# A change to a kernel

A Trainium2 kernel in Tile for eight cores. Each change is traced through the code before it is run; then its result is given, and at the end why.

## The inputs

From the reference program:

~~~python
D_MODEL = 1024
BATCH = 1
SEQ = 2048
DEPTH = 1
CTX_LEN = 256
GRID_W = 64
MIX_WIDTH = D_MODEL
CONV_WIDTH = MIX_WIDTH // 2
RG_WIDTH = MIX_WIDTH - CONV_WIDTH
CONV_K = 31
CONV_PAD = (CONV_K - 1) // 2
RG_CONV_K = 4
RG_PAD_L = RG_CONV_K // 2
RG_PAD_R = RG_CONV_K - 1 - RG_PAD_L
RG_HEADS = 8
RG_HEAD_DIM = RG_WIDTH // RG_HEADS
RG_C = 8.0
FFN_DIM = ((11 * D_MODEL // 4 + 127) // 128) * 128
FFN_CONV_K = 3
N_MOD = 6
LN_EPS = 1e-5
DEEPNORM_ALPHA = (2.0 * DEPTH) ** 0.25
DEEPNORM_BETA = (8.0 * DEPTH) ** -0.25
COL_CONV_GATE = CONV_WIDTH
COL_RG_X = 2 * CONV_WIDTH
COL_RG_GATE = 2 * CONV_WIDTH + RG_WIDTH
IN_COLS = 2 * CONV_WIDTH + 2 * RG_WIDTH
kernel_name = "hybrid_conformer_rglru_dit_trunk"
~~~

The reference program's inputs, by name, type and shape, before any split over the cores:

~~~text
x: bfloat16 [1, 2048, 1024]
c: bfloat16 [1, 1024]
ctx: bfloat16 [1, 256, 1024]
c_ctx: bfloat16 [1024]
w_ada: bfloat16 [1, 1024, 6144]
b_ada: bfloat16 [1, 6144]
w_in: bfloat16 [1, 1024, 2048]
conv_w: bfloat16 [1, 31, 512]
conv_b: bfloat16 [1, 512]
conv_ln_g: bfloat16 [1, 512]
conv_ln_b: bfloat16 [1, 512]
rg_conv_w: bfloat16 [1, 4, 512]
rg_conv_b: bfloat16 [1, 512]
rg_wa: bfloat16 [1, 2, 8, 64, 64]
rg_ba: bfloat16 [1, 2, 512]
rg_wx: bfloat16 [1, 2, 8, 64, 64]
rg_bx: bfloat16 [1, 2, 512]
rg_lambda: bfloat16 [1, 2, 512]
w_out: bfloat16 [1, 1024, 1024]
ln1_g: bfloat16 [1, 1024]
ln1_b: bfloat16 [1, 1024]
ffn_up: bfloat16 [1, 1024, 5632]
ffn_dw: bfloat16 [1, 3, 3, 5632]
ffn_dw_b: bfloat16 [1, 5632]
ffn_down: bfloat16 [1, 2816, 1024]
ln2_g: bfloat16 [1, 1024]
ln2_b: bfloat16 [1, 1024]
~~~

## The kernel

This version passes the check below. Parts that the changes do not touch are left out, as marked.

~~~python
from concourse import bass, mybir
from concourse.masks import make_identity
BF = mybir.dt.bfloat16
F32 = mybir.dt.float32
A = mybir.ActivationFunctionType
O = mybir.AluOpType
E = mybir.EngineType
G = [list(range(8))]
ALPHA = 2.0 ** 0.25
EPS = 1e-5
DBG = None
def input_shard_spec():
    s8 = ("core_a", "core_b", "hbm")
    return {
        "x": (None, s8, None),
        "ctx": (None, s8, None),
        "conv_w": (None, None, s8),
        "conv_b": (None, s8),
        "rg_conv_w": (None, None, s8),
        "rg_conv_b": (None, s8),
        "rg_wa": (None, None, s8, None, None),
        "rg_ba": (None, None, s8),
# ... lines 23 to 26 left out
def kernel(tc, ins, outs):
    nc = tc.nc
    with tc.manual_schedule(engines={E.PE, E.Activation, E.DVE, E.Pool}):
        body(tc, nc, ins, outs[0])
def body(tc, nc, ins, out):
    def dbg(name, ap):
        if DBG is None:
            return
        d = nc.dram_tensor(name, list(ap.shape), ap.dtype)
        nc.sync.dma_start(out=d[tuple(slice(None) for _ in ap.shape)], in_=ap)
        DBG.append(name)
    def xchg(dst, items):
        with tc.collective(replica_groups=G, shared_outs=[dst], sems=1) as cc:
            (r,) = cc.sems
            tot = 0
            for o, i, form, pat, sizes in items:
                tot += cc.remote_dma_broadcast_einops(o, i, remote_sem=r, sizes=sizes, **{form: pat})
            cc.wait_inc(r, tot, acquire=[dst])
    def a2a(dst, o, i):
        xchg(dst, [(o, i, "rearrange", "R p S c -> S p R c", None)])
    def gather(dst, o, i):
        xchg(dst, [(o, i, "repeat", "R p f -> S p R f", None)])
# ... lines 49 to 53 left out
    ):
        def bank(i, dt=F32, shape=None):
            return pp.tile(shape or [128, 512], dt, name=f"pb{i}", tag=f"pb{i}")
        def hold(ap):
            nc.vector.memset(ap, 0.0)
        ident = cp.tile([128, 128], BF, name="ident")
        make_identity(nc, ident[:])
        eps = cp.tile([128, 1], F32, name="eps")
        nc.vector.memset(eps[:], EPS)
        ones_bd = cp.tile([128, 128], BF, name="ones_bd")
# ... lines 64 to 66 left out
        id64 = cp.tile([128, 64], BF, name="id64")
        nc.vector.tensor_tensor(id64[:], ident[:, 0:64], ident[:, 64:128], O.add)
        id32 = cp.tile([128, 32], BF, name="id32")
        nc.vector.tensor_tensor(id32[:], id64[:, 0:32], id64[:, 32:64], O.add)
        WU = cp.tile([128, 8, 704], BF, name="WU")
        DW = cp.tile([128, 6, 9, 32], BF, name="DW")
        DWB = cp.tile([128, 4, 6], F32, name="DWB")
        P3c = cp.tile([128, 32], F32, name="P3c")
        A2 = cp.tile([128, 8, 4], F32, name="A2")
        A2f = A2[:].rearrange("p r b -> p (r b)")
        LT = cp.tile([128, 2, 1024], BF, name="LT")
        LTd = cp.tile([128, 2, 512], BF, name="LTd")
        h2s = cp.tile([128, 2, 8, 128], BF, name="h2s")
        xr1 = cp.tile([128, 2, 1024], BF, name="xr1")
        A2b = cp.tile([128, 32], BF, name="A2b")
        junk = cp.tile([128, 1], F32, name="junk")
        def warm(func):
            nc.scalar.activation(junk[:], eps[:], func)
        with tc.sbuf_pool(name="mix", bufs=1) as mp:
            cin = mp.tile([128, 2, 8], BF, name="cin")
# ... lines 87 to 89 left out
            wadaA = mp.tile([128, 8, 256], BF, name="wadaA")
            nc.sync.dma_start(out=wadaA[:], in_=wada_src[:, :, bass.ds(pid * 256, 256)])
            PbA = mp.tile([2, 128], BF, name="PbA")
# ... lines 93 to 95 left out
            x_sb = mp.tile([128, 2, 1024], BF, name="x_sb", tag="x_sb")
# ... lines 97 to 101 left out
            ctx_sb = mp.tile([32, 1024], BF, name="ctx_sb")
            nc.scalar.dma_start(out=ctx_sb[:], in_=ins["ctx"][0])
            warm(A.Silu)
            win = [mp.tile([128, 8, 512], BF, name=f"win{i}", tag=f"win{i}") for i in range(4)]
            win_src = ins["w_in"][0].rearrange("(k p) n -> p k n", p=128)
            def load_win(i, n):
                c0 = 256 * n
                nc.sync.dma_start(
                    out=win[i][:, :, c0 : c0 + 256], in_=win_src[:, :, 512 * i + c0 : 512 * i + c0 + 256]
                )
            load_win(2, 0)
            P1 = mp.tile([40, 128], BF, name="P1")
# ... lines 114 to 116 left out
            nc.gpsimd.dma_start(out=P1d[37:38], in_=ins["rg_ba"][:])
            nc.gpsimd.dma_start(out=P1d[38:39], in_=ins["rg_bx"][:])
            nc.gpsimd.dma_start(out=P1d[39:40], in_=ins["rg_lambda"][:])
            nc.gpsimd.dma_start(out=P1d[35:36], in_=ins["conv_b"][:].unsqueeze(1).to_broadcast([1, 2, 64]))
            nc.gpsimd.dma_start(out=P1d[0:31], in_=ins["conv_w"][0].unsqueeze(1).to_broadcast([31, 2, 64]))
            XL = mp.tile([128, 2056], BF, name="XL")
            XC = mp.tile([128, 264], BF, name="XC")
            nc.gpsimd.memset(XL[:, 0:2], 0.0)
            nc.gpsimd.memset(XL[:, 2048:2056], 0.0)
            nc.gpsimd.memset(XC[:, 0:2], 0.0)
            nc.gpsimd.memset(XC[:, 256:264], 0.0)
            U = mp.tile([128, 8, 158], BF, name="U")
            nc.gpsimd.memset(U[0:64, 0, 0:15], 0.0)
            nc.gpsimd.memset(U[64:128, 7, 143:158], 0.0)
            WA = mp.tile([128, 2, 128], BF, name="WA")
            nc.vector.memset(WA[:], 0.0)
            WAc = mp.tile([128, 2, 64], BF, name="WAc")
            wadaB = mp.tile([128, 8, 512], BF, name="wadaB")
            P3 = mp.tile([36, 128], BF, name="P3")
            P2 = mp.tile([9, 2, 352], BF, name="P2")
            PB = mp.tile([6, 128], BF, name="PB")
            nc.gpsimd.memset(PB[:], 0.0)
            def load_wadaB():
                hold(wadaB[:, 0, 0:512:256])
                for n in range(2):
                    c0 = 256 * n
                    nc.sync.dma_start(
                        out=wadaB[:, :, c0 : c0 + 256], in_=wada_src[:, :, bass.ds(2048 + c0 + pid * 512, 256)]
                    )
                nc.sync.dma_start(
                    out=P3[32:36, :],
                    in_=ins["b_ada"][:, bass.ds(2048 + pid * 512, 512)].rearrange("o (m n) -> (o m) n", m=4),
                )
            def load_params():
                hold(P3[0:8, 0:2])
                for i, nm in enumerate(["ln1_g", "ln1_b"]):
                    nc.sync.dma_start(out=P3[8 * i : 8 * i + 8, :], in_=ins[nm][0, :].rearrange("(k p) -> k p", p=128))
                for i, nm in enumerate(["conv_ln_g", "conv_ln_b"]):
                    nc.sync.dma_start(
                        out=P3[16 + 8 * i : 24 + 8 * i, :].rearrange("r (q c) -> r q c", q=2),
                        in_=ins[nm][0, :].rearrange("(r c) -> r c", c=64).unsqueeze(1).to_broadcast([8, 2, 64]),
                    )
                nc.sync.dma_start(
                    out=P2[:],
                    in_=ins["ffn_dw"][0].rearrange("a b (g c) -> (a b) g c", g=2)[:, :, bass.ds(pid * 352, 352)],
                )
                for g in range(2):
                    b_src = ins["ffn_dw_b"]
                    nc.sync.dma_start(
                        out=PB[3 * g : 3 * g + 2, :],
                        in_=b_src[0, bass.ds(2816 * g + pid * 352, 256)].rearrange("(i c) -> i c", c=128),
                    )
                    nc.sync.dma_start(
                        out=PB[3 * g + 2 : 3 * g + 3, 0:96], in_=b_src[:, bass.ds(2816 * g + 256 + pid * 352, 96)]
                    )
            wo_src = ins["w_out"][0].rearrange("(r p) d -> p r d", p=64)
            WO = {}
            def load_wo(i, t):
                WO[i] = mp.tile([128, 4, 1024], BF, name=f"WO{i}", tag=t)
                hold(WO[i][:, 0, 0:2])
                for q in range(2):
                    nc.sync.dma_start(out=WO[i][64 * q : 64 * q + 64], in_=wo_src[:, 4 * i : 4 * i + 4, :])
            up_src = ins["ffn_up"][0].rearrange("(k p) (g n) -> p k g n", p=128, g=2)
            def load_late():
                hold(WU[:, 0, 0:704:64])
                for g in range(2):
                    for c0, n, d0 in ((0, 256, 256 * g), (256, 64, 512 + 64 * g), (320, 32, 640 + 32 * g)):
                        nc.sync.dma_start(out=WU[:, :, d0 : d0 + n], in_=up_src[:, :, g, bass.ds(pid * 352 + c0, n)])
                hold(LT[:, :, 0])
                for i, nm in enumerate(["ln1_g", "ln1_b"]):
                    nc.sync.dma_start(out=LT[:, i, :], in_=ins[nm][:, :].to_broadcast([128, 1024]))
            cc16 = mp.tile([128, 2, 8], BF, name="cc16")
# ... lines 189 to 191 left out
            bA = mp.tile([128, 2], F32, name="bA")
# ... lines 193 to 203 left out
            a1 = mp.tile([128, 4], F32, name="a1")
            for m in range(2):
                nc.vector.tensor_scalar(a1[:, 2 * m : 2 * m + 2], a1p[:, 2 * m : 2 * m + 2], bA[:, m : m + 1], None, O.add)
            A1 = mp.tile([128, 8, 4], F32, name="A1")
# ... lines 208 to 219 left out
            xT = mp.tile([128, 8, 2, 128], BF, name="xT")
            ctxT = mp.tile([128, 8, 32], BF, name="ctxT")
# ... lines 222 to 231 left out
            hT = mp.tile([128, 8, 2, 144], BF, name="hT")
            nc.vector.tensor_scalar(A1f[:, 8:16, :], A1f[:, 8:16, :], 1.0, None, O.add)
            for k in range(8):
                o, i = hT[:, k, :, 0:128], xT[:, k]
                if k % 3 == 2:
                    nc.scalar.activation(o, i, A.Identity, scale=A1f[:, 8 + k, 0:1], bias=A1f[:, k, 0:1])
                else:
                    nc.vector.tensor_scalar(o, i, A1f[:, 8 + k, 0:1], A1f[:, k, 0:1], O.mult, O.add)
            ctm = mp.tile([128, 8, 32], BF, name="ctm")
            nc.gpsimd.tensor_tensor(ctm[:], ctxT[:], A1f[:, 8:16, 1:2].to_broadcast([128, 8, 32]), O.mult)
            for h in range(2):
                nc.gpsimd.tensor_tensor(
                    hT[:, :, h, 128:144],
                    ctm[:, :, 16 * h : 16 * h + 16],
                    A1f[:, 0:8, 1:2].to_broadcast([128, 8, 16]),
                    O.add,
                )
            for n in range(5):
                mm(bank(6 + n % 2)[:], lhsT=ident[:], rhs=x_sb[:, 0, 0:512], start=True, stop=True)
            rx = mp.tile([128, 8, 144], BF, name="rx")
            for g, (s0, n) in enumerate(((0, 3), (3, 3), (6, 2))):
                ps = bank(g)
                pv = ps[:, 0:432].rearrange("p (s c) -> p s c", s=3)
                for s in range(n):
                    w0 = 64 * (s0 + s)
                    for k in range(8):
                        for h in range(2):
                            mm(
                                pv[64 * h : 64 * h + 64, s, :],
                                lhsT=win[2][:, k, w0 : w0 + 64],
                                rhs=hT[:, k, h, :],
                                start=k == 0,
                                stop=k == 7,
                            )
                nc.scalar.copy(rx[:, s0 : s0 + n, :], pv[:, 0:n, :])
            pat = "R (h p) S c -> S p R h c"
            with tc.collective(replica_groups=G, shared_outs=[XL[:], XC[:]], sems=1) as cc:
# ... lines 269 to 282 left out
            P1c = mp.tile([128, 40], F32, name="P1c")
            nc.vector.tensor_copy(P1c[:], pt1[:, 0:40])
            CW = mp.tile([128, 2, 64], BF, name="CW")
# ... lines 286 to 290 left out
            sp = mp.tile([128, 4], F32, name="sp")
# ... lines 292 to 295 left out
            hb2 = mp.tile([128, 2], F32, name="hb2")
            nc.vector.tensor_scalar(hb2[:], P1c[:, 37:39], 0.5, None, O.mult)
            for d in range(2):
                sl = slice(64 * d, 64 * d + 64)
                nc.vector.tensor_copy(WA[sl, :, sl], WAc[sl])
            ax = mp.tile([128, 2, 1024], BF, name="ax")
            nc.vector.tensor_scalar(ax[:], x_sb[:], ALPHA, None, O.mult)
            CD = mp.tile([128, 31, 64], BF, name="CD")
            nc.vector.scalar_tensor_tensor(
                CD[:],
                id64[:].unsqueeze(1).to_broadcast([128, 31, 64]),
                0.5,
                P1c[:, 0:31].unsqueeze(2).to_broadcast([128, 31, 64]),
                O.mult,
                O.mult,
            )
            us = mp.tile([128, 8, 128], BF, name="us")
            tg = mp.tile([128, 8, 128], BF, name="tg")
            def proj_h(w, half, b):
                ps = bank(b).rearrange("p (s c) -> p s c", s=4)
                for s in range(4):
                    w0 = 64 * (4 * half + s)
                    for k in range(8):
                        for h in range(2):
                            mm(
                                ps[64 * h : 64 * h + 64, s, :],
                                lhsT=win[w][:, k, w0 : w0 + 64],
                                rhs=hT[:, k, h, 0:128],
                                start=k == 0,
                                stop=k == 7,
                            )
                return ps
            def cg(half):
                ps = proj_h(1, half, 3 + half)
                nc.scalar.activation(tg[:, 4 * half : 4 * half + 4, :], ps, A.Tanh, scale=0.5)
            def cv(half):
                ps = proj_h(0, half, 5 + half)
                sl = slice(4 * half, 4 * half + 4)
                nc.vector.scalar_tensor_tensor(us[:, sl, :], tg[:, sl, :], 1.0, ps, O.add, O.mult)
            pgate = {}
            def gate_mm(half):
                pg = bank(5 + half).rearrange("p (s c) -> p s c", s=4)
                for s in range(4):
                    w0 = 64 * (4 * half + s)
                    for k in range(8):
                        for q in range(2):
                            mm(
                                pg[64 * q : 64 * q + 64, s, :],
                                lhsT=win[3][:, k, w0 : w0 + 64],
                                rhs=hT[:, k, :, 64 * q : 64 * q + 64],
                                start=k == 0,
                                stop=k == 7,
                            )
                pgate[half] = pg
            L = 2304
            xr = mp.tile([128, L], BF, name="xr")
            ta = mp.tile([128, L], F32, name="ta")
            av = mp.tile([128, L], F32, name="av")
            u1 = mp.tile([128, L], BF, name="u1")
            hs = mp.tile([128, L], BF, name="hs")
            chunks = [(0, 256)] + [(256 + 512 * c, 512) for c in range(4)]
            A2s, TI = {}, {}
            def rg_conv(c):
                c0, n = chunks[c]
                src, t0, T = (XC, 0, 256) if c0 == 0 else (XL, c0 - 256, 2048)
                pc = bank((0, 1, 0, 1, 0)[c])
                for p in range(2):
                    f = src[:, t0 + 2 * p : t0 + 2 * p + n]
                    e = T - t0 + 2 * p
                    b = src[:, e - n : e][:, ::-1]
                    mm(pc[0:64, 0:n], lhsT=CW[:, p, :], rhs=f, start=p == 0, stop=p == 1)
                    mm(pc[64:128, 0:n], lhsT=CW[:, p, :], rhs=b, start=p == 0, stop=p == 1)
                sl = slice(c0, c0 + n)
                nc.vector.tensor_scalar(xr[:, sl], pc[:, 0:n], P1c[:, 36:37], None, O.add)
            def rg_gates(c):
                c0, n = chunks[c]
                sl = slice(c0, c0 + n)
                pa = bank((2, 3, 2, 0, 2)[c])
                px = bank((7, 4, 7, 1, 7)[c])
                mm(pa[:, 0:n], lhsT=WA[:, 0, :], rhs=xr[:, sl], start=True, stop=True)
                mm(px[:, 0:n], lhsT=WA[:, 1, :], rhs=xr[:, sl], start=True, stop=True)
                nc.scalar.activation(ta[:, sl], pa[:, 0:n], A.Tanh, scale=0.5, bias=hb2[:, 0:1])
                ti = TI[c] = mp.tile([128, 512], BF, name="ti", bufs=3)
                nc.scalar.activation(ti[:, 0:n], px[:, 0:n], A.Tanh, scale=0.5, bias=hb2[:, 1:2])
                nc.scalar.activation(av[:, sl], ta[:, sl], A.Exp, scale=sp[:, 1:2], bias=sp[:, 1:2])
                a2 = A2s[c] = mp.tile([128, 512], F32, name="a2", bufs=2)
                nc.gpsimd.tensor_tensor(a2[:, 0:n], av[:, sl], av[:, sl], O.mult)
                nc.scalar.activation(ta[:, sl], ta[:, sl], A.Tanh, scale=sp[:, 2:3], bias=sp[:, 2:3])
            def rg_u(c):
                c0, n = chunks[c]
                sl = slice(c0, c0 + n)
                nc.vector.scalar_tensor_tensor(u1[:, sl], TI[c][:, 0:n], 1.0, xr[:, sl], O.add, O.mult)
                nc.vector.scalar_tensor_tensor(ta[:, sl], A2s[c][:, 0:n], 1.0, ta[:, sl], O.add, O.mult)
            def rg_scan(c):
                c0, n = chunks[c]
                sl = slice(c0, c0 + n)
                sq = mp.tile([128, 512], BF, name="sq", bufs=5)
                nc.scalar.activation(sq[:, 0:n], ta[:, sl], A.Sqrt, scale=0.25)
                nc.vector.tensor_tensor(u1[:, sl], u1[:, sl], sq[:, 0:n], O.mult)
                init = 0.0 if c0 == 0 else hs[:, c0 - 1 : c0]
                nc.vector.tensor_tensor_scan(hs[:, sl], av[:, sl], u1[:, sl], init, O.mult, O.add)
            cps = []
            def conv_taps(k0, k1):
                if not cps:
                    cps.extend([bank(3), bank(4)])
                for k in range(k0, k1):
                    for h in range(2):
                        for q in range(2):
                            mm(
                                cps[h][64 * q : 64 * q + 64, :],
                                lhsT=CD[64 * h : 64 * h + 64, k, :],
                                rhs=U[64 * h : 64 * h + 64, :, 64 * q + k : 64 * q + k + 64],
                                start=k == 0,
                                stop=k == 30,
                            )
            pd = {}
            def ada2():
                pb = pd["A"] = bank(5, BF, [128, 1024])
                nc.tensor.transpose(pb[:, 0:36], P3[:], ident[0:36, 0:36])
                a2p = bank(6)
                for m in range(4):
                    for j in range(8):
                        mm(
                            a2p[:, m : m + 1],
                            lhsT=wadaB[:, j, 128 * m : 128 * m + 128],
                            rhs=cc16[:, 0:1, j],
                            start=j == 0,
                            stop=j == 7,
                        )
                nc.vector.tensor_copy(P3c[:], pb[:, 0:32])
                P3b = mp.tile([128, 4], F32, name="P3b")
                nc.vector.tensor_copy(P3b[:], pb[:, 32:36])
                a2c = mp.tile([128, 4], F32, name="a2c")
                nc.vector.tensor_tensor(a2c[:], a2p[:, 0:4], P3b[:], O.add)
                gather(A2[:], A2[:], a2c[:])
            G1r = mp.tile([128, 1024], BF, name="G1r")
            G2r = cp.tile([128, 1024], BF, name="G2r")
            def bcast_row(o, c0, b):
                for e in range(2):
                    pg = bank(b)
                    for k in range(4):
                        c = c0 + 4 * e + k
                        mm(
                            pg[:, 128 * k : 128 * k + 128],
                            lhsT=A2b[:, c : c + 1].to_broadcast([128, 128]),
                            rhs=ident[:],
                            start=True,
                            stop=True,
                        )
                    nc.scalar.copy(o[:, 512 * e : 512 * e + 512], pg[:])
            def fold(e, i, j):
                e.tensor_tensor(WO[i][:, j], WO[i][:, j], G1r[:], O.mult)
            DWc = cp.tile([128, 6, 10], F32, name="DWc")
            DWn = mp.tile([128, 6], F32, name="DWn")
            def dw_params():
                P2x = mp.tile([9, 2, 128], BF, name="P2x")
                nc.vector.tensor_copy(P2x[:, 0, :].rearrange("p (g c) -> p g c", g=2), P2[:, :, 256:320])
                for o in range(2):
                    nc.vector.tensor_copy(
                        P2x[:, 1, 64 * o : 64 * o + 64].rearrange("p (g c) -> p g c", g=2), P2[:, :, 320:352]
                    )
                pb = bank(7, BF, [128, 1024])
                blocks = [P2[:, 0, 0:128], P2[:, 0, 128:256], P2[:, 1, 0:128], P2[:, 1, 128:256], P2x[:, 0, :], P2x[:, 1, :]]
                for b in range(6):
                    nc.tensor.transpose(pb[:, 10 * b : 10 * b + 9], blocks[b], ident[0:9, 0:9])
                nc.tensor.transpose(pb[:, 64:70], PB[:], ident[0:6, 0:6])
                nc.vector.tensor_copy(DWc[:, :, 0:9], pb[:, 0:60].rearrange("p (b r) -> p b r", r=10)[:, :, 0:9])
                nc.vector.tensor_copy(DWn[:], pb[:, 64:70])
            cg(0)
            cg(1)
            rg_conv(0)
            load_wadaB()
            for n in range(2):
                hold(win[3][:, 0, 256 * n : 256 * n + 2])
                load_win(3, n)
            load_params()
            rg_conv(1)
            cv(0)
            rg_gates(0)
            cv(1)
            a2a(U[:], U[:, :, 15:143], us[:])
            rg_gates(1)
            rg_conv(2)
            rg_u(0)
            rg_conv(3)
            ada2()
            rg_gates(2)
            rg_u(1)
            rg_conv(4)
            gate_mm(0)
            rg_u(2)
            nc.vector.tensor_copy(U[64:128, :, 0:15], U[0:64, :, 128:143])
            nc.vector.tensor_copy(U[0:64, :, 143:158], U[64:128, :, 15:30])
            nc.vector.tensor_copy(U[0:64, 1:8, 0:15], U[64:128, 0:7, 128:143])
            nc.vector.tensor_copy(U[64:128, 0:7, 143:158], U[0:64, 1:8, 15:30])
            load_wo(2, "win2")
            load_wo(3, "win1")
            load_wo(0, "win0")
            rg_gates(3)
            nc.vector.tensor_copy(A2b[:], A2f)
            conv_taps(0, 4)
            rg_gates(4)
            bcast_row(G1r[:], 0, 6)
            conv_taps(4, 12)
            gate_mm(1)
            load_wo(1, "win3")
            conv_taps(12, 20)
            dw_params()
            conv_taps(20, 31)
            rg_u(3)
            for j in range(4):
                fold(nc.vector, 2, j)
            rg_u(4)
            for j in range(2):
                fold(nc.gpsimd, 3, j)
            warm(A.Sqrt)
            for c in range(5):
                rg_scan(c)
            yv = mp.tile([128, 8, 2, 64], BF, name="yv")
            nc.scalar.activation(
                yv[:, :, 0, :], cps[0][:].rearrange("p (s t) -> p s t", s=8), A.Identity, bias=P1c[:, 35:36]
            )
            nc.vector.tensor_scalar(
                yv[:, :, 1, :], cps[1][:].rearrange("p (s t) -> p s t", s=8), P1c[:, 35:36], None, O.add
            )
            YC = mp.tile([128, 8, 128], BF, name="YC")
            a2a(YC[:], YC[:], yv[:].rearrange("p s h t -> p s (h t)"))
            warm(A.Gelu_apprx_tanh)
            gate = mp.tile([128, 8, 128], BF, name="gate")
            for half in range(2):
                sl = slice(4 * half, 4 * half + 4)
                nc.scalar.activation(gate[:, sl, :], pgate[half], A.Gelu_apprx_tanh)
            ysq = mp.tile([128, 8, 128], BF, name="ysq")
            hsum = mp.tile([128, 8, 128], BF, name="hsum")
            fw = hs[:, 256:L].rearrange("p (b sh q t) -> p b sh q t", b=2, sh=8, q=2)
            bw = hs[:, 256:L][:, ::-1].rearrange("p (b sh q t) -> p b sh q t", b=2, sh=8, q=2)
            for b in range(2):
                ph = bank(b)
                for q in range(2):
                    mm(ph[64 * q : 64 * q + 64, :], lhsT=ident[:, 0:64], rhs=fw[:, b, :, q, :], start=True, stop=False)
                for q in range(2):
                    mm(ph[64 * q : 64 * q + 64, :], lhsT=ident[:, 64:128], rhs=bw[:, b, :, q, :], start=False, stop=True)
                nc.scalar.copy(hsum[:, 4 * b : 4 * b + 4, :], ph[:].rearrange("p (s c) -> p s c", s=4))
            YH = mp.tile([128, 8, 128], BF, name="YH")
            a2a(YH[:], YH[:], hsum[:])
            warm(A.Sqrt)
            for j in range(2, 4):
                fold(nc.vector, 3, j)
            for j in range(4):
                fold(nc.vector, 0, j)
            for j in range(4):
                fold(nc.gpsimd, 1, j)
            nc.vector.tensor_tensor(ysq[:], YC[:], YC[:], O.mult)
            st = bank(2)
            for r in range(8):
                mm(st[:, 0:128], lhsT=ones_bd[:], rhs=YC[:, r, :], start=r == 0, stop=r == 7)
            st2 = bank(7)
            for r in range(8):
                mm(st2[:, 0:128], lhsT=ones_bd[:], rhs=ysq[:, r, :], start=r == 0, stop=r == 7)
            m2 = mp.tile([128, 128], F32, name="m2")
            nc.scalar.activation(m2[:], st[:, 0:128], A.Square)
            var = mp.tile([128, 128], F32, name="var")
            nc.vector.scalar_tensor_tensor(var[:], m2[:], -1.0, st2[:, 0:128], O.mult, O.add)
            nc.scalar.activation(var[:], var[:], A.Sqrt, bias=eps[:])
            warm(A.Silu)
            rsb = mp.tile([128, 128], BF, name="rsb")
            with nc.allow_low_precision(reason="the factor multiplies a bf16 operand"):
                nc.vector.reciprocal(rsb[:], var[:])
            nm = mp.tile([128, 128], BF, name="nm")
            nc.vector.scalar_tensor_tensor(nm[:], st[:, 0:128], -1.0, rsb[:], O.mult, O.mult)
            yn = mp.tile([128, 8, 128], BF, name="yn")
            ycv = mp.tile([128, 8, 128], BF, name="ycv")
            for r0 in range(0, 8, 2):
                sl = slice(r0, r0 + 2)
                nc.vector.tensor_tensor(yn[:, sl], YC[:, sl], rsb[:].unsqueeze(1).to_broadcast([128, 2, 128]), O.mult)
                nc.vector.tensor_tensor(yn[:, sl], yn[:, sl], nm[:].unsqueeze(1).to_broadcast([128, 2, 128]), O.add)
            for r in range(8):
                nc.scalar.activation(
                    ycv[:, r, :], yn[:, r, :], A.Silu, scale=P3c[:, 16 + r : 17 + r], bias=P3c[:, 24 + r : 25 + r]
                )
            warm(A.Sqrt)
            yrg = mp.tile([128, 8, 128], BF, name="yrg")
            for half in range(2):
                sl = slice(4 * half, 4 * half + 4)
                nc.vector.tensor_tensor(yrg[:, sl], YH[:, sl], gate[:, sl], O.mult)
            dbg("ycv", ycv[:])
            dbg("yrg", yrg[:])
            t1p = [[bank(0), bank(1)], [bank(3), bank(4)]]
            for q in range(2):
                for dh in range(2):
                    mm(
                        t1p[q][dh][:],
                        lhsT=ident[:],
                        rhs=ax[:, q, 512 * dh : 512 * dh + 512],
                        start=True,
# ... lines 591 to 593 left out
            def w_out(r, last=False):
                y = yrg if r >= 8 else ycv
                for dh in range(2):
                    for q in range(2):
                        mm(
                            t1p[q][dh][:],
                            lhsT=y[64 * q : 64 * q + 64, r % 8, :],
                            rhs=WO[r // 4][64 * q : 64 * q + 64, r % 4, 512 * dh : 512 * dh + 512],
                            start=False,
                            stop=last,
                            skip_group_check=True,
                        )
            for r in range(8, 16):
                w_out(r)
            hg = cp.tile([128, 8], F32, name="hg")
            hb = cp.tile([128, 8], F32, name="hb")
            nc.vector.scalar_tensor_tensor(hg[:], A2f[:, 16:24], 1.0, P3c[:, 0:8], O.add, O.mult)
            nc.vector.scalar_tensor_tensor(hb[:], A2f[:, 16:24], 1.0, P3c[:, 8:16], O.add, O.mult)
            nc.vector.tensor_tensor(hb[:], hb[:], A2f[:, 8:16], O.add)
            load_late()
            for sg in range(4):
                for i in range(4):
                    p = 32 * ((i + sg) % 4)
                    nc.gpsimd.tensor_copy(DWB[p : p + 32, sg, :], DWn[32 * i : 32 * i + 32, :])
            for r in range(8):
                w_out(r, r == 7)
            bst = cp.tile([128, 2, 2, 6], F32, name="bst")
            mv = cp.tile([128, 2, 2], F32, name="mv")
            sd = cp.tile([128, 2, 3], F32, name="sd")
            xh = cp.tile([128, 2, 1024], BF, name="xh")
            def stats(q):
                for dh in range(2):
                    nc.vector.bn_stats(bst[:, q, dh, :], t1p[q][dh][:])
                nc.vector.bn_aggr(mv[:, q, :], bst[:, q])
                nc.scalar.activation(sd[:, q, 0:1], mv[:, q, 1:2], A.Sqrt, bias=eps[:])
            def inv(q):
                nc.vector.reciprocal(sd[:, q, 1:2], sd[:, q, 0:1])
                nc.vector.scalar_tensor_tensor(sd[:, q, 2:3], mv[:, q, 0:1], -1.0, sd[:, q, 1:2], O.mult, O.mult)
            def norm(q):
                nc.scalar.activation(xh[:, q, 512:1024], t1p[q][1][:], A.Identity, scale=sd[:, q, 1:2], bias=sd[:, q, 2:3])
                nc.vector.tensor_scalar(xh[:, q, 0:512], t1p[q][0][:], sd[:, q, 1:2], sd[:, q, 2:3], O.mult, O.add)
            def h2_out(q):
                tp = [bank((2, 6)[q] + d, BF, [128, 4, 128]) for d in ((0, 3) if q == 0 else (0, 1))]
                for k in range(8):
                    nc.tensor.transpose(tp[k // 4][:, k % 4, :], xh[:, q, 128 * k : 128 * k + 128], ident[:])
                for k in range(8):
                    o, i = h2s[:, q, k, :], tp[k // 4][:, k % 4, :]
                    if k >= 4:
                        nc.scalar.activation(o, i, A.Identity, scale=hg[:, k : k + 1], bias=hb[:, k : k + 1])
                    else:
                        nc.vector.tensor_scalar(o, i, hg[:, k : k + 1], hb[:, k : k + 1], O.mult, O.add)
            stats(0)
            inv(0)
            norm(0)
            stats(1)
            h2_out(0)
            inv(1)
            norm(1)
            h2_out(1)
        with tc.sbuf_pool(name="ffn", bufs=1) as fp:
            HH = [fp.tile([128, 8, 512], BF, name="H2", tag="H2", bufs=4) for _ in range(4)]
            order = (0, 2, 1, 3)
            H2 = {}
            def h2_gather(n):
                i = order[n]
                v = HH[n][:].rearrange("p R (k c) -> p R k c", k=8)
                H2[i] = v
                xchg(v, [(v, h2s[:, i % 2, :, 64 * (i // 2) : 64 * (i // 2) + 64], "repeat", "R p k t -> S p R k t", None)])
            h2_gather(0)
            z = [fp.tile([128, 34, 66], BF, name=f"z{b}") for b in range(5)]
            zs = fp.tile([128, 18, 66], BF, name="zs")
            for t in z:
                nc.gpsimd.memset(t[:, 0, :], 0.0)
                nc.gpsimd.memset(t[:, 33, :], 0.0)
                nc.gpsimd.memset(t[:, :, 0:1], 0.0)
# ... lines 669 to 672 left out
            for b in range(6):
# ... lines 674 to 678 left out
                )
            nc.vector.tensor_scalar(LT[:], LT[:], ALPHA, None, O.mult)
            for q in range(2):
                nc.gpsimd.tensor_tensor(xr1[:, q], xh[:, q], LT[:, 0, :], O.mult)
                nc.gpsimd.tensor_tensor(xr1[:, q], xr1[:, q], LT[:, 1, :], O.add)
            XR = fp.tile([128, 4, 512], BF, name="XR")
            for h in range(2):
# ... lines 686 to 690 left out
            act = [fp.tile([128, 8, 256], BF, name=f"act{b}") for b in range(3)]
            actR = [fp.tile([128, 8, 256], BF, name=f"actR{b}") for b in range(3)]
            WD = fp.tile([128, 3, 8, 1024], BF, name="WD")
            zero = fp.tile([128, 32], BF, name="zero")
            nc.gpsimd.memset(zero[:], 0.0)
            bcast_row(G2r[:], 24, 7)
            for n in range(8):
                mm(bank(3 + n % 2)[:], lhsT=ident[:], rhs=xh[:, 0, 0:512], start=True, stop=True)
            cnt = [0]
            def evac(o, i):
                cnt[0] += 1
                if cnt[0] % 2:
                    nc.scalar.copy(o, i)
                else:
                    nc.vector.tensor_copy(o, i)
            for n, i in enumerate(order):
                for b in range(5):
                    ps = bank((6 * n + b) % 8)
                    for k in range(8):
                        mm(
                            ps[:],
                            lhsT=WU[:, k, 128 * b : 128 * b + 128],
                            rhs=H2[i][:, :, k, :],
                            start=k == 0,
                            stop=k == 7,
                        )
                    evac(z[b][:, 1 + i : 33 : 4, 1:65], ps[:].rearrange("p (R t) -> p R t", R=8))
                ps = bank((6 * n + 5) % 8)
                for k in range(8):
                    for rg in range(2):
                        mm(
                            ps[64 * rg : 64 * rg + 64, 0:256],
                            lhsT=WU[:, k, 640:704],
                            rhs=H2[i][:, 4 * rg : 4 * rg + 4, k, :],
                            start=k == 0,
                            stop=k == 7,
                        )
                evac(zs[:, 1 + i : 17 : 4, 1:65], ps[:, 0:256].rearrange("p (R t) -> p R t", R=4))
                if n == 0:
                    for i, nm in enumerate(["ln2_g", "ln2_b"]):
                        for e in range(2):
                            nc.sync.dma_start(
                                out=LTd[64 * e : 64 * e + 64, i],
                                in_=ins[nm][:, 512 * e : 512 * e + 512].to_broadcast([64, 512]),
                            )
                if n == 1:
                    hold(WD[:, :, :, 0])
                    wd_src = ins["ffn_down"][0].rearrange("(R q) d -> q R d", R=8)
                    for b in range(3):
# ... lines 740 to 749 left out
                if n >= 2:
                    for x in range(12 * (n - 2), 12 * (n - 1)):
                        e = nc.vector if x % 3 == 0 else nc.gpsimd
                        e.tensor_tensor(WD[:, x // 8, x % 8], WD[:, x // 8, x % 8], G2r[:], O.mult)
            def tile_mm(ps, sg, i, zt, zg, db, tap, r0):
                dy, dx = divmod(tap, 3)
                p, q = 32 * ((i + sg) % 4), 32 * zg
                mm(
                    ps[sg][p : p + 32, :],
                    lhsT=DW[q : q + 32, db, tap, :],
                    rhs=zt[q : q + 32, r0 + dy : r0 + dy + 8, dx : dx + 64],
                    start=tap == 0,
                    stop=tap == 8,
                )
            def conv_block(b, b0):
                ps = [bank(b0 + i) for i in range(4)]
                for tap in range(9):
                    for sg in range(4):
                        for i in range(4):
                            tile_mm(ps, sg, i, z[b], i, b, tap, 8 * sg)
                return ps
            def conv_rest(gate, b0):
                ps = [bank(b0 + i) for i in range(4)]
                for sg in range(4):
                    p = 32 * ((3 + sg) % 4)
                    mm(ps[sg][p : p + 32, :], lhsT=zero[p : p + 32, :], rhs=z[4][p : p + 32, 0:8, 0:64], start=True, stop=True)
                for tap in range(9):
                    for sg in range(4):
                        for i in range(2):
                            tile_mm(ps, sg, i, z[4], 2 * gate + i, 4, tap, 8 * sg)
                    for sg in range(4):
                        tile_mm(ps, sg, 2, zs, 2 * (sg // 2) + gate, 5, tap, 8 * (sg % 2))
                return ps
            def gelu(pg, b, sg):
                ge = fp.tile([128, 512], BF, name="ge", bufs=6)
                nc.scalar.activation(ge[:], pg[sg][:], A.Gelu_apprx_tanh, bias=DWB[:, sg, 3 + b : 4 + b])
                return ge
            def gmul(pu, b, sg, ge):
                nc.vector.scalar_tensor_tensor(
                    act[b][:, 2 * sg : 2 * sg + 2, :].rearrange("p c t -> p (c t)"),
                    pu[sg][:],
                    DWB[:, sg, b : b + 1],
                    ge[:],
                    O.add,
                    O.mult,
                )
# ... lines 796 to 820 left out
            def finish(i, t):
                bs = fp.tile([128, 6], F32, name="bs", bufs=2)
                v2 = fp.tile([128, 8], F32, name="v2", bufs=2)
# ... lines 824 to 832 left out
                fs = fp.tile([128, 512], BF, name="fs", bufs=2)
                ft = fp.tile([128, 512], F32, name="ft", bufs=2)
# ... lines 835 to 838 left out
                FN = fp.tile([128, 8, 512], BF, name="FN", tag="H2", bufs=4)
# ... lines 840 to 854 left out
~~~

## The check

Each version is built for the chip and then run in the instruction-level simulator with its race detector on. The run must end, and the outputs must be finite and agree with the reference within bounds. A version can fail by a data race, a semaphore race, a deadlock, NaN or inf, wrong values, a read of memory that it has not written, or a refusal by the build. The simulator fills memory that was never written with NaN and refuses most reads of bytes that still belong to an earlier tile. Tile gives a tile its slot at its first write; tiles of one tag take their slots in the order in which the code first writes them, while other ready work may be reordered; a deadlock over slots is found when the kernel is built.

## Change 1, to the kernel above

~~~diff
--- before.py
+++ after.py
@@ -246,7 +246,7 @@
                     A1f[:, 0:8, 1:2].to_broadcast([128, 8, 16]),
                     O.add,
                 )
-            for n in range(5):
+            for n in range(4):
                 mm(bank(6 + n % 2)[:], lhsT=ident[:], rhs=x_sb[:, 0, 0:512], start=True, stop=True)
             rx = mp.tile([128, 8, 144], BF, name="rx")
             for g, (s0, n) in enumerate(((0, 3), (3, 3), (6, 2))):
@@ -311,9 +311,11 @@
             )
             us = mp.tile([128, 8, 128], BF, name="us")
             tg = mp.tile([128, 8, 128], BF, name="tg")
-            def proj_h(w, half, b):
+            def proj_h(w, half, b, mid=None):
                 ps = bank(b).rearrange("p (s c) -> p s c", s=4)
                 for s in range(4):
+                    if s == 2 and mid is not None:
+                        mid()
                     w0 = 64 * (4 * half + s)
                     for k in range(8):
                         for h in range(2):
@@ -328,8 +330,8 @@
             def cg(half):
                 ps = proj_h(1, half, 3 + half)
                 nc.scalar.activation(tg[:, 4 * half : 4 * half + 4, :], ps, A.Tanh, scale=0.5)
-            def cv(half):
-                ps = proj_h(0, half, 5 + half)
+            def cv(half, mid):
+                ps = proj_h(0, half, 5 + half, mid)
                 sl = slice(4 * half, 4 * half + 4)
                 nc.vector.scalar_tensor_tensor(us[:, sl, :], tg[:, sl, :], 1.0, ps, O.add, O.mult)
             pgate = {}
@@ -391,7 +393,8 @@
                 sl = slice(c0, c0 + n)
                 sq = mp.tile([128, 512], BF, name="sq", bufs=5)
                 nc.scalar.activation(sq[:, 0:n], ta[:, sl], A.Sqrt, scale=0.25)
-                nc.vector.tensor_tensor(u1[:, sl], u1[:, sl], sq[:, 0:n], O.mult)
+                e = nc.vector if c < 2 else nc.gpsimd
+                e.tensor_tensor(u1[:, sl], u1[:, sl], sq[:, 0:n], O.mult)
                 init = 0.0 if c0 == 0 else hs[:, c0 - 1 : c0]
                 nc.vector.tensor_tensor_scan(hs[:, sl], av[:, sl], u1[:, sl], init, O.mult, O.add)
             cps = []
@@ -430,9 +433,9 @@
                 gather(A2[:], A2[:], a2c[:])
             G1r = mp.tile([128, 1024], BF, name="G1r")
             G2r = cp.tile([128, 1024], BF, name="G2r")
-            def bcast_row(o, c0, b):
+            def bcast_row(o, c0, bs):
                 for e in range(2):
-                    pg = bank(b)
+                    pg = bank(bs[e])
                     for k in range(4):
                         c = c0 + 4 * e + k
                         mm(
@@ -442,7 +445,7 @@
                             start=True,
                             stop=True,
                         )
-                    nc.scalar.copy(o[:, 512 * e : 512 * e + 512], pg[:])
+                    nc.vector.tensor_copy(o[:, 512 * e : 512 * e + 512], pg[:])
             def fold(e, i, j):
                 e.tensor_tensor(WO[i][:, j], WO[i][:, j], G1r[:], O.mult)
             DWc = cp.tile([128, 6, 10], F32, name="DWc")
@@ -461,53 +464,47 @@
                 nc.tensor.transpose(pb[:, 64:70], PB[:], ident[0:6, 0:6])
                 nc.vector.tensor_copy(DWc[:, :, 0:9], pb[:, 0:60].rearrange("p (b r) -> p b r", r=10)[:, :, 0:9])
                 nc.vector.tensor_copy(DWn[:], pb[:, 64:70])
+            def u_halo():
+                nc.vector.tensor_copy(U[64:128, :, 0:15], U[0:64, :, 128:143])
+                nc.vector.tensor_copy(U[0:64, :, 143:158], U[64:128, :, 15:30])
+                nc.vector.tensor_copy(U[0:64, 1:8, 0:15], U[64:128, 0:7, 128:143])
+                nc.vector.tensor_copy(U[64:128, 0:7, 143:158], U[0:64, 1:8, 15:30])
             cg(0)
             cg(1)
             rg_conv(0)
             load_wadaB()
-            for n in range(2):
-                hold(win[3][:, 0, 256 * n : 256 * n + 2])
-                load_win(3, n)
+            hold(win[3][:, 0, 0:2])
+            load_win(3, 0)
+            rg_conv(1)
+            rg_gates(0)
+            cv(0, lambda: (rg_gates(1), rg_u(0)))
+            rg_conv(2)
+            cv(1, lambda: (rg_u(1), rg_gates(2)))
+            a2a(U[:], U[:, :, 15:143], us[:])
+            rg_conv(3)
+            gate_mm(0)
+            rg_gates(3)
+            rg_u(2)
+            rg_conv(4)
+            ada2()
+            rg_u(3)
+            rg_gates(4)
+            u_halo()
+            hold(win[3][:, 0, 256:258])
+            load_win(3, 1)
             load_params()
-            rg_conv(1)
-            cv(0)
-            rg_gates(0)
-            cv(1)
-            a2a(U[:], U[:, :, 15:143], us[:])
-            rg_gates(1)
-            rg_conv(2)
-            rg_u(0)
-            rg_conv(3)
-            ada2()
-            rg_gates(2)
-            rg_u(1)
-            rg_conv(4)
-            gate_mm(0)
-            rg_u(2)
-            nc.vector.tensor_copy(U[64:128, :, 0:15], U[0:64, :, 128:143])
-            nc.vector.tensor_copy(U[0:64, :, 143:158], U[64:128, :, 15:30])
-            nc.vector.tensor_copy(U[0:64, 1:8, 0:15], U[64:128, 0:7, 128:143])
-            nc.vector.tensor_copy(U[64:128, 0:7, 143:158], U[0:64, 1:8, 15:30])
             load_wo(2, "win2")
             load_wo(3, "win1")
             load_wo(0, "win0")
-            rg_gates(3)
+            conv_taps(0, 8)
             nc.vector.tensor_copy(A2b[:], A2f)
-            conv_taps(0, 4)
-            rg_gates(4)
-            bcast_row(G1r[:], 0, 6)
-            conv_taps(4, 12)
+            bcast_row(G1r[:], 0, (0, 1))
+            rg_u(4)
+            conv_taps(8, 16)
             gate_mm(1)
-            load_wo(1, "win3")
-            conv_taps(12, 20)
-            dw_params()
-            conv_taps(20, 31)
-            rg_u(3)
             for j in range(4):
                 fold(nc.vector, 2, j)
-            rg_u(4)
-            for j in range(2):
-                fold(nc.gpsimd, 3, j)
+            conv_taps(16, 31)
             warm(A.Sqrt)
             for c in range(5):
                 rg_scan(c)
@@ -520,6 +517,11 @@
             )
             YC = mp.tile([128, 8, 128], BF, name="YC")
             a2a(YC[:], YC[:], yv[:].rearrange("p s h t -> p s (h t)"))
+            load_wo(1, "win3")
+            for j in range(2):
+                fold(nc.gpsimd, 3, j)
+            bcast_row(G2r[:], 24, (2, 7))
+            dw_params()
             warm(A.Gelu_apprx_tanh)
             gate = mp.tile([128, 8, 128], BF, name="gate")
             for half in range(2):
@@ -540,46 +542,22 @@
             a2a(YH[:], YH[:], hsum[:])
             warm(A.Sqrt)
             for j in range(2, 4):
-                fold(nc.vector, 3, j)
+                fold(nc.gpsimd, 3, j)
             for j in range(4):
                 fold(nc.vector, 0, j)
-            for j in range(4):
-                fold(nc.gpsimd, 1, j)
             nc.vector.tensor_tensor(ysq[:], YC[:], YC[:], O.mult)
             st = bank(2)
             for r in range(8):
                 mm(st[:, 0:128], lhsT=ones_bd[:], rhs=YC[:, r, :], start=r == 0, stop=r == 7)
             st2 = bank(7)
+            for j in range(2):
+                fold(nc.vector, 1, j)
             for r in range(8):
                 mm(st2[:, 0:128], lhsT=ones_bd[:], rhs=ysq[:, r, :], start=r == 0, stop=r == 7)
-            m2 = mp.tile([128, 128], F32, name="m2")
-            nc.scalar.activation(m2[:], st[:, 0:128], A.Square)
-            var = mp.tile([128, 128], F32, name="var")
-            nc.vector.scalar_tensor_tensor(var[:], m2[:], -1.0, st2[:, 0:128], O.mult, O.add)
-            nc.scalar.activation(var[:], var[:], A.Sqrt, bias=eps[:])
-            warm(A.Silu)
-            rsb = mp.tile([128, 128], BF, name="rsb")
-            with nc.allow_low_precision(reason="the factor multiplies a bf16 operand"):
-                nc.vector.reciprocal(rsb[:], var[:])
-            nm = mp.tile([128, 128], BF, name="nm")
-            nc.vector.scalar_tensor_tensor(nm[:], st[:, 0:128], -1.0, rsb[:], O.mult, O.mult)
-            yn = mp.tile([128, 8, 128], BF, name="yn")
-            ycv = mp.tile([128, 8, 128], BF, name="ycv")
-            for r0 in range(0, 8, 2):
-                sl = slice(r0, r0 + 2)
-                nc.vector.tensor_tensor(yn[:, sl], YC[:, sl], rsb[:].unsqueeze(1).to_broadcast([128, 2, 128]), O.mult)
-                nc.vector.tensor_tensor(yn[:, sl], yn[:, sl], nm[:].unsqueeze(1).to_broadcast([128, 2, 128]), O.add)
-            for r in range(8):
-                nc.scalar.activation(
-                    ycv[:, r, :], yn[:, r, :], A.Silu, scale=P3c[:, 16 + r : 17 + r], bias=P3c[:, 24 + r : 25 + r]
-                )
-            warm(A.Sqrt)
             yrg = mp.tile([128, 8, 128], BF, name="yrg")
             for half in range(2):
                 sl = slice(4 * half, 4 * half + 4)
                 nc.vector.tensor_tensor(yrg[:, sl], YH[:, sl], gate[:, sl], O.mult)
-            dbg("ycv", ycv[:])
-            dbg("yrg", yrg[:])
             t1p = [[bank(0), bank(1)], [bank(3), bank(4)]]
             for q in range(2):
                 for dh in range(2):
@@ -605,6 +583,32 @@
                         )
             for r in range(8, 16):
                 w_out(r)
+            m2 = mp.tile([128, 128], F32, name="m2")
+            nc.scalar.activation(m2[:], st[:, 0:128], A.Square)
+            var = mp.tile([128, 128], F32, name="var")
+            nc.vector.scalar_tensor_tensor(var[:], m2[:], -1.0, st2[:, 0:128], O.mult, O.add)
+            nc.scalar.activation(var[:], var[:], A.Sqrt, bias=eps[:])
+            warm(A.Silu)
+            rsb = mp.tile([128, 128], BF, name="rsb")
+            with nc.allow_low_precision(reason="the factor multiplies a bf16 operand"):
+                nc.vector.reciprocal(rsb[:], var[:])
+            nm = mp.tile([128, 128], BF, name="nm")
+            nc.vector.scalar_tensor_tensor(nm[:], st[:, 0:128], -1.0, rsb[:], O.mult, O.mult)
+            yn = mp.tile([128, 8, 128], BF, name="yn")
+            ycv = mp.tile([128, 8, 128], BF, name="ycv")
+            for r0 in range(0, 8, 2):
+                sl = slice(r0, r0 + 2)
+                nc.vector.tensor_tensor(yn[:, sl], YC[:, sl], rsb[:].unsqueeze(1).to_broadcast([128, 2, 128]), O.mult)
+                nc.vector.tensor_tensor(yn[:, sl], yn[:, sl], nm[:].unsqueeze(1).to_broadcast([128, 2, 128]), O.add)
+            for r in range(8):
+                nc.scalar.activation(
+                    ycv[:, r, :], yn[:, r, :], A.Silu, scale=P3c[:, 16 + r : 17 + r], bias=P3c[:, 24 + r : 25 + r]
+                )
+            warm(A.Sqrt)
+            for j in range(2, 4):
+                fold(nc.vector, 1, j)
+            dbg("ycv", ycv[:])
+            dbg("yrg", yrg[:])
             hg = cp.tile([128, 8], F32, name="hg")
             hb = cp.tile([128, 8], F32, name="hb")
             nc.vector.scalar_tensor_tensor(hg[:], A2f[:, 16:24], 1.0, P3c[:, 0:8], O.add, O.mult)
@@ -645,8 +649,8 @@
             stats(0)
             inv(0)
             norm(0)
+            h2_out(0)
             stats(1)
-            h2_out(0)
             inv(1)
             norm(1)
             h2_out(1)
@@ -693,7 +697,6 @@
             WD = fp.tile([128, 3, 8, 1024], BF, name="WD")
             zero = fp.tile([128, 32], BF, name="zero")
             nc.gpsimd.memset(zero[:], 0.0)
-            bcast_row(G2r[:], 24, 7)
             for n in range(8):
                 mm(bank(3 + n % 2)[:], lhsT=ident[:], rhs=xh[:, 0, 0:512], start=True, stop=True)
             cnt = [0]
@@ -727,6 +730,7 @@
                         )
                 evac(zs[:, 1 + i : 17 : 4, 1:65], ps[:, 0:256].rearrange("p (R t) -> p R t", R=4))
                 if n == 0:
+                    hold(LTd[:, :, 0])
                     for i, nm in enumerate(["ln2_g", "ln2_b"]):
                         for e in range(2):
                             nc.sync.dma_start(
~~~

### Trace

1. Hunks in order.
 - Warm-up matmuls on banks 6 and 7 go from five to four.
 - `proj_h` gains `mid`, called at `s == 2`; `cv` passes it through. Banks 5 and 6 for `cv`.
 - `rg_scan` puts the `u1` product for c = 2, 3, 4 on Pool.
 - `bcast_row` takes two banks and evacuates on DVE.
 - The four `U` halo copies become `u_halo`.
 - The main sequence is reordered: `win[3]` loads split, `load_params` later, `gate_mm(0)` moved before `ada2`, `rg_gates`, `rg_u`, `conv_taps` and `load_wo(1, "win3")` shifted.
 - `G2r` broadcast (banks 2, 7) and `dw_params` (bank 7) follow the `YC` exchange.
 - Folds of `WO` change engine or place; the statistics block moves after `w_out(8..15)`.
 - `h2_out(0)` precedes `stats(1)`; the old `G2r` call goes; `hold(LTd[:, :, 0])` is added.

2. Warm-up. Trips n = 0 to 3 write banks 6, 7, 6, 7, and no one reads these results. Dropping a fifth trip removes one bank 6 tile and no data.

3. `mid` callbacks. In `cv(0, ...)`, bank 5 is partly filled at s = 0, 1; then `rg_gates(1)` writes banks 3 and 4. Does that collide with `cg`? Each `cg` reader is `nc.scalar.activation(tg[...], ps, A.Tanh, ...)`, issued earlier on ACT, so both banks can be released. `xr` chunk 1 comes from `rg_conv(1)`, already traced. In `cv(1, ...)`, bank 6 is open while `rg_gates(2)` writes banks 2 and 7; their former readers belong to `rg_gates(0)`, earlier on ACT. Chunk 2 of `xr` comes from `rg_conv(2)`, just before. Closed.

4. Ring tiles. `ti` has three slots: c = 3 reuses the slot of c = 0, whose reader `rg_u(0)` is traced inside `cv(0)`; c = 4 reuses that of c = 1, read by `rg_u(1)` inside `cv(1)`. `a2` has two slots: c = 2 needs `rg_u(0)`, c = 3 needs `rg_u(1)`, c = 4 needs `rg_u(2)`. The new order has `rg_u(2)` after `rg_gates(3)` and before `rg_gates(4)`. Each release precedes its reuse, so these rings do not lock.

5. Bank capacity. `bank` uses `tag=f"pb{i}"` for i = 0..7, each [128, 512] fp32, which is 2048 bytes per partition. Eight tags take 16 KiB; the Trainium skill's PSUM page gives 8 banks of 2 KiB, so every tag has exactly one slot. The pool line itself is left out, but two slots per tag would need 32 KiB.

6. Bank 5 in the new order:
 - `cv(0)`: writer `proj_h(0, 0, 5, mid)`; reader the DVE `scalar_tensor_tensor` into `us`, directly after. Released.
 - `gate_mm(0)`: `pg = bank(5 + half)` with half = 0; 4 × 8 × 2 matmuls, then `pgate[half] = pg`. Its only reader is `nc.scalar.activation(gate[:, sl, :], pgate[half], A.Gelu_apprx_tanh)`, traced after the `YC` exchange.
 - `ada2()`: `pb = pd["A"] = bank(5, BF, [128, 1024])`, first written by `nc.tensor.transpose(pb[:, 0:36], ...)`. No hunk changes this function.
 The question is whether that transpose can ever get the slot. It must wait until the Gelu has read `pgate[0]`.

7. Following the wait. PE, Activation, DVE and Pool are under `tc.manual_schedule`, so their instructions keep the written order. On PE, the `ada2` transpose precedes the matmuls of `rg_gates(4)`: `pa = bank(2)`, `px = bank(7)`. On ACT, the Tanh of `rg_gates(4)` reads those banks and precedes the Gelu. Therefore: the transpose waits for the Gelu; the Gelu sits behind the ACT Tanh of chunk 4; that Tanh waits for PE matmuls queued behind the transpose. The circle closes with no outside exit. In the former order `ada2()` came before `gate_mm(0)`, and its bank 5 readers, the copies to `P3c` and `P3b`, were inside `ada2` itself, so the slot was free in time.

8. Could the Gelu be reordered ahead? ACT is one of the manually ordered engines, and the skill describes its queue as strict FIFO. The Gelu also follows the `rg_scan` Sqrt activations and `yv`, which needs `cps` from all 31 taps, also later on PE. Several paths close the same circle.

9. `ada2` inputs. The transpose reads all 36 rows of `P3[:]`. `load_wadaB` writes rows 32:36; rows 0:31 come from `load_params`, now traced after `ada2`. Who writes rows 0 to 31 before the transpose? No printed line does. This is a second fault: unwritten bytes, NaN in the simulator, would reach `pb`, which the copy to `P3c` reads. The later `load_params` would order itself after that read rather than supply it. It would show at run time only.

10. Remaining banks. `gate_mm(1)` on bank 6 follows `ada2`'s `a2p`, whose reader is the DVE add. `bcast_row(G1r[:], 0, (0, 1))` follows `rg_conv(4)` (bank 0) and `rg_conv(3)` with `rg_gates(3)` (bank 1), all read earlier. `bcast_row(G2r[:], 24, (2, 7))` follows `rg_gates(4)`; `dw_params` then reuses bank 7 after the DVE copy. `st` and `st2` take banks 2 and 7 afterwards. `m2` and `var` read them before `h2_out(0)` takes banks 2 and 5.

11. Weights and operands. `gate_mm(0)` reads columns 0:256 of `win[3]`, loaded by `load_win(3, 0)`; `gate_mm(1)` reads 256:512 after `load_win(3, 1)`. `load_wo(1, "win3")` follows both. The Pool products and folds touch only SBUF; the new DVE evacuation of PSUM into bf16 SBUF is legal by the skill's PSUM access table. `w_out(8..15)` uses `WO[2]` and `WO[3]`, whose folds are traced earlier; `WO[1]` is folded fully before `w_out(0..7)`.

12. Weighing. The bank 5 cycle is certain, follows from one slot and fixed engine order, and is found while the slots are assigned at build. The unwritten rows of `P3` are equally certain in the code but need a simulated run, which is not reached. The forecast is a deadlock over tag `pb5` between `gate_mm(0)` and `ada2`.

Verdict before the run: it deadlocks (chance of passing: 2 in 100).

### Result

The version deadlocked.

~~~text
concourse.bass_interp.DeadlockException: Deadlock detected!
Tile pb5_870 (needed by I-871, InstMatmult from kernel.py::417) is waiting for a slot of tag 'pb5' (without tag= or offset=, a tile's tag is its name) of pool 'psum' (bufs=1); all of that tag's slots are held by pb5_786.
If the tiles on a line above must be live at the same time, raise bufs= for their tag or give some of them another tag.
Core 0, ins I-873, InstMatmult from kernel.py::421 deadlocked waiting for instruction I-871, InstMatmult from kernel.py::417 to start in instruction I-873
Core 0, ins I-874, InstMatmult from kernel.py::421 deadlocked waiting for instruction I-873, InstMatmult from kernel.py::421 to start in instruction I-874
Core 0, ins I-875, InstMatmult from kernel.py::421 deadlocked waiting for instruction I-874, InstMatmult from kernel.py::421 to start in instruction I-875
Core 0, ins I-882, InstMatmult from kernel.py::421 deadlocked waiting for instruction I-880, InstMatmult from kernels/tile_own_8
~~~

## Trying a fix

Steps 6 and 7 found it: pb5_870 is ada2's `pb`, needed by I-871 at line 417, and pb5_786 is likely gate_mm(0)'s. The core 0 list is cut. Step 9's unwritten P3 rows also need a cure. Bank 3 is free here, so gate_mm(0) keeps its place.

~~~diff
--- before.py
+++ after.py
@@ -414,5 +414,5 @@
             pd = {}
             def ada2():
-                pb = pd["A"] = bank(5, BF, [128, 1024])
+                pb = pd["A"] = bank(3, BF, [128, 1024])
                 nc.tensor.transpose(pb[:, 0:36], P3[:], ident[0:36, 0:36])
                 a2p = bank(6)
@@ -482,4 +482,5 @@
             cv(1, lambda: (rg_u(1), rg_gates(2)))
             a2a(U[:], U[:, :, 15:143], us[:])
+            load_params()
             rg_conv(3)
             gate_mm(0)
@@ -493,5 +494,4 @@
             hold(win[3][:, 0, 256:258])
             load_win(3, 1)
-            load_params()
             load_wo(2, "win2")
             load_wo(3, "win1")
~~~

Bank 3 was last read by the Tanh of rg_gates(1), before ada2, and conv_taps takes it only after the copies to P3c and P3b, so no wait points forward. The tile still fills 2048 bytes. The four parameter loads now write P3 rows 0 to 31 before the transpose reads them. What remains is a fault further on that the deadlock hid, in the moved folds, the halo or the statistics; none shows in the printed order. Chance of passing: 85 in 100.

The patched version passed the check.

The run confirms the two mends together; neither was tested alone, so no run showed the unwritten `P3` rows fail, and the patched version was not run on a chip. The patch cures the deadlock and leaves `gate_mm(0)` ahead of `ada2()`. It gives up the late `load_params()`, now before `u_halo()` and `load_win(3, 1)`. Another place to mend was to put `gate_mm(0)` back after `ada2()`.

## Why change 1 failed

A tile of a one-slot tag can be written only after the last use of the tile before it, so that use must not depend on the new write or on work queued behind it. The rule comes from the slot message and from the written order under `tc.manual_schedule`. In the passing kernel `ada2()` came before `gate_mm(0)`, and its bank 5 readers were its own DVE copies to `P3c` and `P3b`.

On a chip. The build stops while the instructions are being ordered, so no program exists and nothing reaches a chip.

The trace in hindsight. Steps 6 and 7 decided it, and they hold. Step 5 inferred one slot per tag because the pool line is left out; the message's `bufs=1` settles that. Step 9 named a second fault, which the failing run did not reach. The patched version does not have it, since `load_params()` is now called before `ada2()`.

To carry over. When a reorder moves a tile with a late last use ahead of another tile of the same one-slot tag, check that this last use does not sit, on an engine in written order, behind work that needs the second tile.
